# A change to a kernel

A Trainium2 kernel in Tile. Each change is traced through the code before it is run; then its result is given, and at the end why.

## The inputs

From the reference program:

~~~python
D_MODEL = 2048
BATCH = 1
SEQ = 256
DEPTH = 2
NORM_EPS = 1e-6
BLOCK = 128
LRU_WIDTH = 1024
LRU_BLOCKS = 8
LRU_BLOCK_DIM = LRU_WIDTH // LRU_BLOCKS
CONV_WIDTH = 4
LRU_C = 8.0
SWA_Q_HEADS = 16
SWA_KV_HEADS = 2
SWA_HEAD_DIM = 64
SWA_GROUP = SWA_Q_HEADS // SWA_KV_HEADS
SWA_WIDTH = SWA_Q_HEADS * SWA_HEAD_DIM
SWA_KV_WIDTH = SWA_KV_HEADS * SWA_HEAD_DIM
WINDOW = 128
EVEN_SPLITS = [LRU_WIDTH, LRU_WIDTH, SWA_WIDTH, SWA_KV_WIDTH, SWA_KV_WIDTH, SWA_WIDTH]
EVEN_IN = sum(EVEN_SPLITS)
EVEN_MIX = LRU_WIDTH + SWA_WIDTH
MLA_HEADS = 8
MLA_Q_RANK = 768
MLA_KV_RANK = 512
MLA_NOPE = 128
MLA_ROPE = 64
MLA_V = 128
MLA_WIDTH = MLA_HEADS * MLA_V
ROPE_THETA = 10000.0
DIFF_HEADS = 8
DIFF_QK = 64
DIFF_V = 2 * DIFF_QK
DIFF_QK_WIDTH = DIFF_HEADS * 2 * DIFF_QK
DIFF_WIDTH = DIFF_HEADS * DIFF_V
DIFF_LAYER_IDX = 1
DIFF_LAMBDA_INIT = 0.8 - 0.6 * math.exp(-0.3 * DIFF_LAYER_IDX)
ODD_IN = sum(ODD_SPLITS)
ODD_MIX = MLA_WIDTH + DIFF_WIDTH
GRID_W = 64
CTX_LEN = 256
def setup_inputs(seed=0):
    out = dict(first_inputs(seed))
    for name, value in second_inputs(seed + 1).items():
        if name != "x":
            out[name + "_2"] = value
    return out
def setup_inputs(seed=0):
    import zlib
    import numpy as np
    out = dict(_drawn_inputs(seed))
    spreads = {}
    factors = {'l0_gate_x_b': 8.0,
     'l0_gate_a_b': 8.0,
     'l0_sinks': 6.919,
     'l1_q_norm': 8.0,
     'l1_kv_norm': 8.0,
     'l1_lambda_q2': 4.414,
     'l1_lambda_k2': 3.03,
     'l1_subln': 4.736,
     'norm_w_2': 4.799,
     'final_norm_w_2': 2.816}
    for name, (base, spread) in spreads.items():
        noise = np.random.default_rng([zlib.crc32(name.encode()), seed]).standard_normal(out[name].shape)
        drawn = base * np.exp(spread * noise) if base else spread * noise
        out[name] = __import__('jax').numpy.asarray(drawn.astype(out[name].dtype))
    for name, factor in factors.items():
        out[name] = (out[name] * factor).astype(out[name].dtype)
    return out
~~~

## The kernel

This version passes the check below. Parts that the changes do not touch are left out, as marked.

~~~python
import math
import numpy as np
import concourse.bass as bass
import concourse.tile as tile
from concourse import mybir
F32 = mybir.dt.float32
F32R = mybir.dt.float32r
AF = mybir.ActivationFunctionType
ALU = mybir.AluOpType
AX = mybir.AxisListType
T = 256
EPS = 1e-6
NEG = -1.0e30
LAMBDA_INIT = 0.8 - 0.6 * math.exp(-0.3)
PAR = [
    ("g", 32), ("fg", 16), ("cw", 32), ("cb", 8), ("gxb", 8), ("gab", 8), ("lam", 8),
    ("qn", 6), ("kvn", 4), ("subln", 1), ("adab", 96), ("nw", 32), ("odw", 96),
    ("c", 16), ("cc", 16), ("sinks", 16), ("decay", 16),
]
PAR_OFF = {}
_o = 0
for _n, _w in PAR:
    PAR_OFF[_n] = _o
    _o += _w
PAR_W = _o
class Slots:
    def __init__(self, pool, tag, n):
        self.pool, self.tag = pool, tag
        self.free = [f"{tag}{i}" for i in range(n)]
        self.held = {}
        self.count = 0
    def take(self, shape, dt=F32):
        tag = self.free.pop(0)
        self.count += 1
        t = self.pool.tile(shape, dt, tag=tag, name=f"{tag}_{self.count}")
        self.held[id(t)] = (tag, t)
        return t
    def give(self, *tiles):
        for t in tiles:
            self.free.append(self.held.pop(id(t))[0])
class Task:
    def __init__(self, gen, prio):
        self.gen, self.prio, self.done, self.ready = gen, prio, False, 0.0
        self.link = None, 0.0
class Load:
    def __init__(self, k, eng, cost):
        self.k, self.eng, self.cost, self.at = k, eng, cost, 0.0
    def __getattr__(self, name):
        f = getattr(self.eng, name)
        def call(*a, **kw):
            o = kw["out"] if "out" in kw else a[0]
            n = 1
            for d in o.shape[1:]:
                n *= d
            k = self.k
            if k.last is not self:
                if k.last is not None:
                    self.at = max(self.at, k.chain + k.HOP)
                k.last = self
            self.at += self.cost(name, n, kw)
            k.chain = self.at
            return f(*a, **kw)
        return call
def dve_cost(name, n, kw):
    if name in ("tensor_copy", "tensor_scalar", "memset"):
        return 0.08 + n * 0.55e-3
    if name == "reciprocal":
        return 0.08 + n * 6.3e-3
    if name == "tensor_tensor_scan":
        return 0.08 + n * 2.1e-3
    if name in ("reduce_max", "reduce_sum"):
        return 0.08 + 1.05e-3 * (768 if name == "reduce_max" else 512)
    return 0.08 + n * 1.05e-3
def act_cost(name, n, kw):
    return 0.13 + n * 0.8e-3 + (1.3 if kw.get("func") in (AF.Sqrt, AF.Sigmoid) else 0.0)
def pe_cost(name, n, kw):
    if name == "transpose":
        return 0.11
    return max(n, 128) * (0.42e-3 if kw["lhsT"].dtype == F32R else 1.69e-3)
class Op:
    def __init__(self, k, nkt):
        self.k, self.nkt = k, nkt
        self.tiles = {}
    def need(self, kt):
        g = kt // 4
        if g not in self.tiles:
            self.tiles[g] = self.k.get(self.k.S8, [128, 2, 4, T], F32R)
        return self.tiles[g]
    def hi(self, kt):
        return self.tiles[kt // 4][:, 0, kt % 4, :]
    def lo(self, kt):
        return self.tiles[kt // 4][:, 1, kt % 4, :]
    def put(self, kt, z, n=2):
        t = self.need(kt)
        hi = t[:, 0, kt % 4:kt % 4 + n, :]
        self.k.A.copy(hi, z)
        self.k.V.tensor_sub(t[:, 1, kt % 4:kt % 4 + n, :], z, hi.bitcast(F32))
    def free(self):
        self.k.S8.give(*self.tiles.values())
        self.tiles = {}
class Chunk:
    def __init__(self, src, C, KT, banks, pre=None, sub_pre=None, post=None, tail=0):
        self.src, self.C, self.KT, self.banks = src, C, KT, banks
        self.pre, self.sub_pre, self.post, self.tail = pre, sub_pre, post, tail
class Rms:
    def __init__(self, k, acc):
        self.k, self.acc = k, acc
        self.n = 0
        self.ps = None
    def square(self, out, x, cols=None):
        if cols is None:
            self.k.A.activation(out=out, in_=x, func=AF.Square)
        else:
            for i, c in enumerate(cols):
                self.k.A.activation(out=out[:, i, :], in_=x[:, i, :], func=AF.Square, scale=c)
    def add(self, x, cols=None):
        first = self.n == 0
        self.n += 1
        sq = self.acc if first else self.k.ev()
        self.square(sq, x, cols)
        if not first:
            self.k.V.tensor_add(self.acc, self.acc, sq)
    def matmul(self, o, start, stop, n=2):
        for i in range(n):
            self.k.P.matmul(self.ps[:, 0:T], lhsT=self.k.ones, rhs=o[:, i, :], start=start and i == 0, stop=stop and i == n - 1)
    def fold(self):
        self.k.V.tensor_add(self.acc[:, 0, :], self.acc[:, 0, :], self.acc[:, 1, :])
    def sum_acc(self):
        self.ps = self.k.get(self.k.PB, [128, 512])
        self.matmul(self.acc, True, False, 1)
    def last(self, x, cols=None):
        self.lastsq = self.k.ev()
        for i in range(2):
            self.square(self.lastsq[:, i:i + 1, :], x[:, i:i + 1, :], None if cols is None else cols[i:i + 1])
    def sums(self):
        self.matmul(self.lastsq, False, True)
        return self.ps[:, 0:T]
    def rstd(self, out, n):
        self.k.rstd(out, self.sums(), n)
        self.k.PB.give(self.ps)
class Kern:
    LA = 3
    LAH = 4
    SQ = (8, 10, 14, 16)
    L0AH = 4
    TAIL = (1, 2, 1, 2, 3)
    RB = 4
    AHEAD = (3.0, 2.0)
    MARGIN = 0.3
    HOP = 0.0
    def __init__(self, tc, a, out, stop=None):
        self.tc, self.a, self.out, self.stop = tc, a, out, stop
        self.nc = tc.nc
        self.V, self.A, self.P = (
            Load(self, e, c) for e, c in ((tc.nc.vector, dve_cost), (tc.nc.scalar, act_cost), (tc.nc.tensor, pe_cost)))
        self.last, self.chain = None, 0.0
        self.pend = [], []
        self.tasks = []
        self.chunks = []
        self.dq = 0.0
        self.quiet = False
    def spawn(self, gen, prio=0):
        t = Task(gen, prio)
        self.tasks.append(t)
        self.tasks.sort(key=lambda x: x.prio)
        return t
    def ahead(self, prio):
        if self.quiet:
            return -1e9
        return self.AHEAD[0] if prio <= 0 else self.AHEAD[1]
    def round(self, forced=False, upto=99):
        moved = False
        for t in list(self.tasks):
            if t.prio > upto:
                break
            while True:
                if not forced:
                    late = max(self.V.at, self.A.at) - self.P.at
                    if late > self.ahead(t.prio) or t.ready > self.P.at - self.MARGIN:
                        break
                self.last, self.chain = t.link
                try:
                    c = next(t.gen)
                    t.link = self.last, self.chain
                except StopIteration:
                    t.done = True
                    self.tasks.remove(t)
                    moved = True
                    break
                if c is None:
                    break
                moved = True
                if forced or c != "go":
                    t.ready = max(self.chain, c) if c != "go" else 0.0
                    break
        return moved
    def force(self, cond, upto=99):
        while not cond():
            if not self.round(True, upto) and not self.round(True):
                raise RuntimeError("background work is stuck")
    def finish(self, *tasks):
        self.force(lambda: all(t.done for t in tasks), max(t.prio for t in tasks) if tasks else 0)
    def get(self, slots, shape, dt=F32):
        self.force(lambda: slots.free)
        return slots.take(shape, dt)
    def bget(self, slots, n, shape, dt=F32):
        while len(slots.free) < n:
            yield None
        return [slots.take(shape, dt) for _ in range(n)]
    def dma(self, out, in_):
        n = 4
        for d in out.shape:
            n *= d
        self.dq = max(self.dq, self.P.at) + n / 360e3
        self.nc.sync.dma_start(out=out, in_=in_)
        return self.dq + 3.0
    def ev(self):
        return self.evp.tile([128, 2, T], F32, tag="ev", name="ev")
    def add(self, *a, **kw):
        c = Chunk(*a, **kw)
        self.chunks.append(c)
        return c
    def run(self):
        subs, raws, off = [], [], 0
        for c in self.chunks:
            nr = ns = max(1, 1024 // c.C)
            for r0 in range(0, c.KT, nr):
                n = min(nr, c.KT - r0)
                raws.append([c, r0, n, None, off])
                off += 128 * n * c.C
                for s0 in range(r0, r0 + n, ns):
                    m = min(ns, r0 + n - s0)
                    subs.append([c, s0, m, len(raws) - 1, s0 + m == r0 + n, None, 0.0])
        def load(i):
            if i >= len(raws):
                return
            c, r0, n, _, o = raws[i]
            t = self.rawp.tile([128, n, c.C], F32, tag="raw", name="raw")
            self.dma(t.rearrange("p k c -> p (k c)"), self.a["stream"][o:o + 128 * n * c.C].rearrange("(p w) -> p w", p=128))
            raws[i][3] = t
        def split(i):
            if i >= len(subs):
                return
            c, s0, m, r, last = subs[i][:5]
            raw, r0 = raws[r][3], raws[r][1]
            src = raw[:, s0 - r0:s0 - r0 + m, :]
            hi = self.hip.tile([128, m, c.C], F32R, tag="hi", name="hi")
            lo = self.lop.tile([128, m, c.C], F32R, tag="lo", name="lo")
            free = subs[i - self.LA - 1][6] if i > self.LA else 0.0
            self.A.at = max(self.A.at, free)
            self.last = None
            self.A.copy(hi, src)
            self.V.tensor_sub(lo, src, hi.bitcast(F32))
            subs[i][5:7] = [(hi, lo), self.V.at]
            if last:
                load(r + self.RB)
        self.start(load)
        c = subs[0][0]
        c.pre()
        c.sub_pre(-self.L0AH, 2)
        split(0)
        c.sub_pre(-self.L0AH, 4)
        for i in range(1, self.LA):
            split(i)
        done = self.LA
        group = []
        for i in range(len(subs)):
            c, s0, m = subs[i][:3]
            self.cur = (self.chunks.index(c), s0)
            def splits():
                nonlocal done
                while done <= i + self.LA:
                    split(done)
                    done += 1
            if not c.sub_pre and not group:
                splits()
            if s0 == 0 and c.pre and i:
                c.pre()
            if c.sub_pre:
                c.sub_pre(s0, m)
                splits()
            self.last = None
            if s0 == 0:
                c.ps = [self.psp.tile([128, 512], F32, tag="mm", name="mm") for _ in c.banks]
            last = s0 + m == c.KT
            if not group:
                group = [i]
                while c.tail and s0 + c.tail * m >= c.KT and group[-1] + 1 < len(subs) and subs[group[-1] + 1][0] is c:
                    group.append(group[-1] + 1)
                self.P.at = max([self.P.at] + [subs[g][6] for g in group])
                end = subs[group[-1]][1] + subs[group[-1]][2] == c.KT
                for ps, (entries, evac) in zip(c.ps, c.banks):
                    for ei, e in enumerate(entries):
                        for g in group:
                            self.products(c, ps, ei, e, *subs[g][1:3], *subs[g][5])
                    if end:
                        evac(ps)
                        self.last = None
                for g in group:
                    subs[g][6] = self.P.at
            if i == group[-1]:
                group = []
            if last:
                self.last = None
                self.settle()
                self.last = None
                if c.post:
                    c.post()
            self.quiet = c.tail and s0 + 3 * m >= c.KT
            self.round()
        self.force(lambda: not self.tasks)
        self.end()
    @staticmethod
    def wsrc(name, r0, c0, C):
        return name, r0, ((c0, C),)
    def products(self, c, ps, ei, e, s0, m, hi, lo):
        for j in range(m):
            kt = s0 + j
            if e[0] == "S":
                _, c0, op, o0 = e
                w = slice(c0, c0 + 128)
                passes = ((hi[:, j, w], op.hi(kt)), (hi[:, j, w], op.lo(kt)), (lo[:, j, w], op.hi(kt)))
                o = ps[:, o0:o0 + T]
            else:
                _, c0, n, op, tok, o0 = e
                w = slice(c0, c0 + n)
                tk = slice(tok * 128, tok * 128 + 128)
                xh, xl = op.hi(kt)[:, tk], op.lo(kt)[:, tk]
                passes = ((xh, hi[:, j, w]), (xh, lo[:, j, w]), (xl, hi[:, j, w]))
                o = ps[:, o0:o0 + n]
            for pi, (l, r) in enumerate(passes):
                self.P.matmul(
                    o, lhsT=l, rhs=r,
                    start=kt == 0 and ei == 0 and pi == 0,
                    stop=kt == c.KT - 1 and pi == 2,
                    skip_group_check=True,
                )
    def v2(self, ps):
        return ps.rearrange("p (a t) -> p a t", a=2)
    def rstd(self, out, sums, n):
        self.A.activation(out=out, in_=sums, func=AF.Sqrt, scale=1.0 / n, bias=self.eps)
        self.V.reciprocal(out, out)
    def spread(self, out, r):
        for t in range(2):
            self.P.matmul(out[:, t * 128:t * 128 + 128], lhsT=r[:, t:t + 1].to_broadcast([128, 128]), rhs=self.ident, start=True, stop=True)
    def build(self):
        tc = self.tc
        from contextlib import ExitStack
        with ExitStack() as ctx:
            def pool(name, bufs, **kw):
                return ctx.enter_context(tc.tile_pool(name=name, bufs=bufs, **kw))
            PS = bass.MemoryType.PSUM
# ... lines 353 to 365 left out
    def phases(self):
        self.phase_l0()
        if self.stop != "l0":
            self.phase_l1()
            if self.stop != "l1":
                self.phase_e()
                if self.stop != "e":
                    self.phase_o()
    @classmethod
    def plan(cls):
        k = cls.__new__(cls)
        k.V = k.A = k.P = k.nc = k.a = k.stop = None
        k.chunks, k.acol = [], [None] * 3
        k.phases()
        return [(c.src, c.C, c.KT) for c in k.chunks]
    def par(self, name, i=0, n=1):
        o = PAR_OFF[name] + i
        return self.par_t[:, o:o + n]
    def consts(self):
        t = lambda name, shape, dt=F32: self.cp.tile(shape, dt, name=name)
# ... lines 386 to 411 left out
        def load_x(c0, c1):
            for t in range(2):
                nc.sync.dma_start(out=xs[t][:, c0:c1], in_=a["x"][t * 128:(t + 1) * 128, c0:c1])
# ... lines 415 to 428 left out
    def turn(self, kt):
        V, A, P = self.V, self.A, self.P
        while self.turned < min(kt, 16):
# ... lines 432 to 438 left out
            self.turned += 2
            if self.turned in self.SQ:
                i = self.SQ.index(self.turned)
                t, q = i % 2, i // 2
                A.activation(out=self.waste[:, 0:1024], in_=self.xs[t][:, q * 1024:(q + 1) * 1024], func=AF.Square, accum_out=self.sm0[:, 2 * t + q:2 * t + q + 1])
# ... lines 444 to 446 left out
    def first_norm(self):
        V, A, P = self.V, self.A, self.P
# ... lines 449 to 459 left out
    def sqrt_table(self):
        self.A.activation(out=self.junk, in_=self.eps, func=AF.Sqrt)
    def x2(self, kt, n=2):
        return self.xT[kt // 8][:, kt % 8:kt % 8 + n, :]
    def small_setup(self):
        V, A = self.V, self.A
# ... lines 466 to 506 left out
    def make_h(self, op, xof, gcol, rstd, shift=None):
        V, A = self.V, self.A
        st = {"n": 0, "z": {}}
        def first(k):
            z = st["z"][k] = self.ev()
            x = xof(k)
            t = op.need(k)
            for j in range(2):
                V.scalar_tensor_tensor(z[:, j, :], x[:, j, :], gcol(k + j), rstd, op0=ALU.mult, op1=ALU.mult)
            if shift is None:
                A.copy(t[:, 0, k % 4:k % 4 + 2, :], z)
            else:
                for j in range(2):
                    A.activation(out=t[:, 0, (k + j) % 4, :], in_=z[:, j, :], func=AF.Identity, bias=shift(k + j))
        def second(k):
            z, t = st["z"].pop(k), op.need(k)
            hi = t[:, 0, k % 4:k % 4 + 2, :].bitcast(F32)
            lo = t[:, 1, k % 4:k % 4 + 2, :]
            if shift is None:
                V.tensor_sub(lo, z, hi)
            else:
                for j in range(2):
                    V.scalar_tensor_tensor(lo[:, j, :], z[:, j, :], shift(k + j), hi[:, j, :], op0=ALU.add, op1=ALU.subtract)
        def upto(kt):
            while st["n"] < 18 and st["n"] - 2 < kt:
                k = st["n"]
                if k < 16:
                    first(k)
                if k:
                    second(k - 2)
                st["n"] += 2
# ... lines 538 to 540 left out
        def upto(kt):
            while st["n"] < min(kt, 16):
                k = st["n"]
                x, t = self.x2(k), op.need(k)
                for j in range(2):
                    self.A.mul(t[:, 0, (k + j) % 4, :], x[:, j, :], gcol(k + j))
                for j in range(2):
                    hi, lo = t[:, 0, (k + j) % 4, :].bitcast(F32), t[:, 1, (k + j) % 4, :]
                    self.V.scalar_tensor_tensor(lo, x[:, j, :], gcol(k + j), hi, op0=ALU.mult, op1=ALU.subtract)
                st["n"] += 2
        return upto
    def scaled(self, out, ps, n=2):
        r = self.rst[0][:, None, :].to_broadcast([128, 2, T]) if n == 2 else self.rst[0]
        self.V.tensor_tensor(out=out, in0=self.v2(ps) if n == 2 else ps[:, 0:T], in1=r, op=ALU.mult)
    def gate(self, ps, o, op, kt, raw=False, done=None):
        V, A = self.V, self.A
# ... lines 557 to 566 left out
        def second():
            V.scalar_tensor_tensor(z, z, 1.0, o, op0=ALU.add, op1=ALU.mult)
            A.copy(hi, z)
            if done:
                done()
        def third():
            V.tensor_sub(lo, z, hi.bitcast(F32))
        self.pend[0].append(second)
        self.pend[1].append(third)
    def settle(self):
        for fs in self.pend:
            for f in fs:
                f()
            fs.clear()
    def S(self, *cols_ops):
        return [("S", c0, op, i * T) for i, (c0, op) in enumerate(cols_ops)]
    def attn(self, score, mask, scale, sinks, mix, pv, deps=()):
        V, A, P = self.V, self.A, self.P
# ... lines 585 to 643 left out
    def phase_l0(self):
        V, A, P = self.V, self.A, self.P
# ... lines 646 to 650 left out
        def pre0():
            st["make"] = self.make_raw(h, lambda k: self.par("g", k))
            st["lx"] = self.S8.take([128, 8, T])
        def pre_sub(s0, m):
            self.turn(s0 + m + self.L0AH)
            st["make"](s0 + m + self.L0AH)
        def ev_lx(kt):
            def f(ps):
                self.finish(self.norm0)
                self.scaled(st["lx"][:, kt:kt + 2, :], ps)
            return f
# ... lines 662 to 725 left out
        def post_lx0():
            st["lru"] = self.spawn(lru(), -1)
        def post_lx():
            st["lx1"] = True
            self.setup = self.spawn(self.small_setup(), -2)
            self.spawn_ada_first()
            st["q"] = self.get(self.S8, [128, 8, T])
# ... lines 733 to 748 left out
            def score(ps):
                q, k = st["q"], st["kd"][g]
                for o, n in ((0, 128), (128, 256)):
                    for e in range(2):
                        b = slice(64 * e, 64 * e + 64)
                        P.matmul(ps[e][:, o:o + n], lhsT=q[b, j, o:o + 128], rhs=k[b, 0:n], start=True, stop=True)
            def pv(t, ps):
                c = slice(64 * g, 64 * g + 64)
                v = st["vt"]
                for i, o, x in ((0, 0, True), (0, 128, False), (1, 128, True)):
                    for e in range(2):
                        b = slice(64 * e, 64 * e + 64)
                        P.matmul(ps[b, o:o + 128], lhsT=v[:, i, c], rhs=t[:, e, o + 128 * i:o + 128 * i + 128], start=i == 0, stop=x)
# ... lines 762 to 766 left out
        def ev_q(kt):
            def f(ps):
                self.scaled(st["q"][:, kt:kt + 2, :], ps)
                if kt == 0:
                    st["o"] = self.get(self.S8, [128, 8, T])
                    st["swa"] = []
                for j in (kt, kt + 1):
                    st["swa"].append(self.spawn(swa(j)))
            return f
        def ev_lg(kt):
            def f(ps):
                self.finish(st["lru"])
                self.gate(ps, st["hl"][:, kt:kt + 2, :], ya, kt, True, kt == 6 and (lambda: self.S8.give(st["hl"])))
            return f
        def swa_free():
            self.S8.give(st["o"], st["q"])
            self.S4.give(st["kx"])
        def ev_sg(kt):
            def f(ps):
                self.finish(*st["swa"][kt:kt + 2])
                self.gate(ps, st["o"][:, kt:kt + 2, :], ya, 8 + kt, True, kt == 6 and swa_free)
            return f
        def two(c0, k0, ev, op, **kw):
            self.add(self.wsrc(w, 0, c0 + k0 * 128, 512), 512, 16,
                     [(self.S((0, op), (128, op)), ev(k0)), (self.S((256, op), (384, op)), ev(k0 + 2))], **kw)
# ... lines 792 to 838 left out
    def phase_l1(self):
        V, A, P = self.V, self.A, self.P
# ... lines 841 to 845 left out
        def pre0():
            st["norm"] = self.spawn(norm(), -3)
            st["cq"] = self.S8.take([128, 6, T])
            st["ckv"] = self.S8.take([128, 4, T])
            st["rq"], st["rkv"] = Rms(self, self.acc[0]), Rms(self, self.acc[1])
# ... lines 851 to 865 left out
        def ev_c(name, kt, rms, last):
            def f(ps):
                self.finish(st["norm"])
                x = st[name][:, kt:kt + 2, :]
                self.scaled(x, ps)
                (st[rms].last if last else st[rms].add)(x)
            return f
        def swap_rope(dst, raw, cos, sin, quads):
            t = self.ev()
            for s, d, n in quads:
                V.tensor_tensor(out=t[d:d + n, 0, :], in0=raw[s:s + n], in1=sin[s:s + n], op=ALU.mult)
            V.tensor_tensor(out=dst, in0=raw, in1=cos, op=ALU.mult)
            V.tensor_add(dst, dst, t[:, 0, :])
        QUADS = [(0, 32, 32), (32, 0, 32), (64, 96, 32), (96, 64, 32)]
        def ev_kr(ps):
            q = st["qrx"]
            raw = self.ev()
            self.scaled(raw[:, 0, :], ps, 1)
            swap_rope(q[:, 4, :], raw[:, 0, :], q[:, 5, :], q[:, 6, :], QUADS)
# ... lines 885 to 904 left out
            def f():
                st["n" + name] = self.spawn(task(), -2)
            return f
        def ev_qn(hp):
            def f(ps):
                if hp == 0:
                    st["qn"] = self.get(self.S8, [128, 8, T])
                A.copy(st["qn"][:, 2 * hp:2 * hp + 2, :], self.v2(ps))
            return f
        def ev_qr(hp):
            def f(ps):
                q = st["qrx"]
                raw = self.ev()
                A.copy(raw[:, 0, :], ps[:, 0:T])
                swap_rope(q[:, hp, :], raw[:, 0, :], q[:, 5, :], q[:, 6, :], QUADS)
            return f
        def ev_kn(hp):
            def f(ps):
                if hp == 0:
                    st["kn"] = self.get(self.S8, [128, 8, T])
                A.copy(st["kn"][:, 2 * hp:2 * hp + 2, :], self.v2(ps))
            return f
        def mla(hp):
            def score(ps):
                qn, kn, q = st["qn"], st["kn"], st["qrx"]
                for o, n in ((0, 128), (128, 256)):
                    for e in range(2):
                        hd = 2 * hp + e
                        P.matmul(ps[e][:, o:o + n], lhsT=qn[:, hd, o:o + 128], rhs=kn[:, hd, 0:n], start=True, stop=False)
                    for e in range(2):
                        b = slice(64 * e, 64 * e + 64)
                        P.matmul(ps[e][:, o:o + n], lhsT=q[b, hp, o:o + 128], rhs=q[b, 4, 0:n], start=False, stop=True)
            def pv(t, ps):
                v = st["v"]
                for e in range(2):
                    c = slice((2 * hp + e) * 128, (2 * hp + e) * 128 + 128)
                    o = e * T
                    P.matmul(ps[:, o:o + 128], lhsT=v[:, 0, c], rhs=t[:, e, 0:128], start=True, stop=True)
                    P.matmul(ps[:, o + 128:o + 256], lhsT=v[:, 0, c], rhs=t[:, e, 128:256], start=True, stop=False)
                    P.matmul(ps[:, o + 128:o + 256], lhsT=v[:, 1, c], rhs=t[:, e, 256:384], start=False, stop=True)
# ... lines 945 to 951 left out
        def ev_v(hp):
            def f(ps):
                if hp == 0:
                    st["v"] = self.get(self.S8, [128, 2, 1024])
                    st["oc"] = self.get(self.S8, [128, 8, T])
                    st["mla"] = []
                A.copy(st["v"][:, :, hp * 256:hp * 256 + 256], self.v2(ps))
                st["mla"].append(self.spawn(mla(hp)))
            return f
        def ev_dv(tok, c):
            def f(ps):
                if (tok, c) == (0, 0):
                    st["dv"] = self.get(self.S8, [128, 2, 1024])
                A.mul(st["dv"][:, tok, c * 512:c * 512 + 512], ps, st["rt"][:, tok:tok + 1])
                if (tok, c) == (1, 1):
                    self.SM.give(st["rt"])
            return f
        def ev_d(name, kt):
            def f(ps):
                if kt == 0:
                    st[name] = self.get(self.S8, [128, 8, T])
                self.scaled(st[name][:, kt:kt + 2, :], ps)
            return f
# ... lines 975 to 979 left out
                def score(ps):
                    q, k = st["dq"], st["dk"]
                    for o, n in ((0, 128), (128, 256)):
                        for e in range(2):
                            b = slice(64 * e, 64 * e + 64)
                            P.matmul(ps[e][:, o:o + n], lhsT=q[b, hd, o:o + 128], rhs=k[b, hd, 0:n], start=True, stop=True)
                def pv(t, ps):
                    v = st["dv"]
                    c = slice(hd * 128, hd * 128 + 128)
                    P.matmul(ps[:, 0:128], lhsT=t[:, 0, 0:128], rhs=v[:, 0, c], start=True, stop=True)
                    P.matmul(ps[:, 128:256], lhsT=t[:, 0, 128:256], rhs=v[:, 0, c], start=True, stop=False)
                    P.matmul(ps[:, 128:256], lhsT=t[:, 0, 256:384], rhs=v[:, 1, c], start=False, stop=True)
# ... lines 992 to 1012 left out
        def ev_dk(kt):
            g = ev_d("dk", kt)
            def f(ps):
                g(ps)
                if kt == 0:
                    st["od"] = self.get(self.S8, [128, 8, T])
                    st["diff"] = []
                st["diff"].append(self.spawn(diff(kt // 2)))
            return f
        def ev_mg(kt):
            def f(ps):
                self.finish(*st["mla"])
                self.gate(ps, st["oc"][:, kt:kt + 2, :], y, kt, True, kt == 6 and (lambda: self.S8.give(st["oc"])))
            return f
        def ev_dg(kt):
            def f(ps):
                self.finish(st["diff"][kt // 2])
                self.gate(ps, st["od"][:, kt:kt + 2, :], y, 8 + kt, True,
                          kt == 6 and (lambda: self.S8.give(st["dq"], st["dk"], st["dv"], st["od"])))
            return f
        def dv(c):
            add(src(w, 0, 4416 + c * 512, 512), 512, 16, [([("M", 0, 512, h, t, 0)], ev_dv(t, c)) for t in range(2)])
        S = self.S
        add, src = self.add, self.wsrc
        def tables():
            q = st["qrx"] = self.get(self.S8, [128, 7, T])
            self.nc.sync.dma_start(out=q[:, 5:7, :], in_=a["c_rope1"].rearrange("p (a t) -> p a t", a=2))
            self.spawn(self.lambdas(), prio=1)
# ... lines 1041 to 1069 left out
        def post_out0():
            self.ctx_t = self.spawn(self.ctx_norm(), prio=1)
        self.chunks[n0].post = post_out0
    def ctx_src(self, q):
        return self.a["ctx_2"][:, q * 512:(q + 1) * 512].rearrange("(t p) c -> p t c", p=128)
    def ctx_norm(self):
        V, A = self.V, self.A
# ... lines 1077 to 1088 left out
    def lambdas(self):
        V, A = self.V, self.A
# ... lines 1091 to 1101 left out
    def phase_e(self):
        V, A, P = self.V, self.A, self.P
# ... lines 1104 to 1133 left out
        def post0():
            st["x1"] = self.spawn(x1())
            self.ada_t1 = self.spawn(self.ada_all([(0, c, (0,)) for c in range(8, 12)] + [(1, c, (0,)) for c in range(8)]), prio=5)
        def x1():
            V.reciprocal(self.rst[0], self.rst[0])
            yield 0
            for kt in range(0, 16, 2):
                x = self.x2(kt)
                for j in range(2):
                    V.scalar_tensor_tensor(x[:, j, :], x[:, j, :], self.par("fg", kt + j), self.rst[0], op0=ALU.mult, op1=ALU.mult)
                yield 0
        def ev_u(G, tok):
            def f(ps):
                if tok == 0:
                    st["u", G] = self.get(self.S4, [128, 2, 512])
                A.copy(st["u", G][:, tok, :], ps)
            return f
        def ev_gb(G, kt):
            def f(ps):
                if kt == 0:
                    st["sg", G] = self.get(self.S4, [128, 4, T])
                p = self.v2(ps)
                o = st["sg", G][:, kt:kt + 2, :]
                A.activation(out=o, in_=p, func=AF.Tanh, scale=0.5)
                V.scalar_tensor_tensor(o, o, 1.0, p, op0=ALU.add, op1=ALU.mult)
                if kt == 2:
                    st["four"].append(self.spawn(fourier(G)))
            return f
# ... lines 1162 to 1208 left out
        def pre_outb():
            self.finish(st["x1"], *st["four"])
            st["hc"] = self.spawn(make_hc(), prio=-1)
# ... lines 1212 to 1215 left out
            def fetch(q):
                (z,) = yield from self.bget(self.S4, 1, [128, 2, 512])
                tiles[q] = z, self.dma(z, self.ctx_src(q))
# ... lines 1219 to 1242 left out
        def pre_2():
            self.finish(st["hc"])
            self.xd = self.dram.tile([2, 128, 8 * T], F32, name="xd")
            for i in range(2):
                self.nc.sync.dma_start(out=self.xd[i], in_=self.xT[i].rearrange("p k t -> p (k t)"))
            self.S8.give(*self.xT)
            tab = st["tab2"] = self.get(self.S4, [128, 896])
            self.nc.sync.dma_start(out=tab, in_=a["c_ret"])
            st["ret"] = []
        def ev_qk(p, i):
            def f(ps):
                if i == 0:
                    st["qk", p] = self.get(self.S8, [128, 6, T])
                dst = st["qk", p][:, 2 * i:2 * i + 2, :]
                if i == 0:
                    A.copy(dst, self.v2(ps))
                else:
                    A.mul(dst, self.v2(ps), 128 ** -0.5)
            return f
        def ev_vv(p, i):
            def f(ps):
                if i == 0:
                    st["v", p] = self.get(self.S8, [128, 4, 512])
                A.copy(st["v", p][:, i, :], ps)
                if i == 3:
                    st["ret"].append(self.spawn(retention(p)))
            return f
        def retention(p):
# ... lines 1271 to 1287 left out
            R = tab[:, 0:384]
# ... lines 1289 to 1343 left out
        def ev_ga(p, i):
            def f(ps):
                self.finish(st["ret"][p])
                self.gate(ps, st["o", p][:, i], ya, 4 * p + 2 * i, False, i == 1 and (lambda: self.S4.give(st["o", p])))
            return f
        def pre_outa():
            hc_h_free()
            self.xT = [self.get(self.S8, [128, 8, T]) for _ in range(2)]
            for i in range(2):
                self.nc.sync.dma_start(out=self.xT[i].rearrange("p k t -> p (k t)"), in_=self.xd[i])
            self.S4.give(st["tab2"])
        def hc_h_free():
            h.free()
# ... lines 1357 to 1365 left out
        def ga(p):
            add(src(w, 0, 4096 + 512 * p, 512), 512, 16, [(S((0, h), (128, h)), ev_ga(p, 0)), (S((256, h), (384, h)), ev_ga(p, 1))])
# ... lines 1368 to 1379 left out
    def phase_o(self):
        V, A, P = self.V, self.A, self.P
# ... lines 1382 to 1386 left out
        def pre0():
            self.finish(self.ada_t1)
            V.scalar_tensor_tensor(ac[2], self.ada[1, 0][:, 1, :], 1.0, self.par("nw", 16, 16), op0=ALU.add, op1=ALU.mult)
            self.rmss[0].rstd(self.rst[0], 2048)
            st["make"] = self.make_h(h, self.x2, lambda k: ac[2][:, k:k + 1], self.rst[0], shift=lambda k: self.ada[1, 0][:, 0, k:k + 1])
        def post0():
            self.ada_t2 = self.spawn(gate_row(), prio=5)
        def gate_row():
            for c in range(4):
                yield from self.ada_gen(1, 8 + c, (0,), self.row_end(c))
        def ev_cg(b, kt):
            def f(ps):
                if kt == 0:
                    st["c", b] = self.get(self.S4, [128, 4, T])
                    st["z", b] = self.get(self.S4, [128, 4, T])
                A.copy(st["z", b][:, kt:kt + 2, :], self.v2(ps))
            return f
        def ev_xt(b, kt):
            def f(ps):
                zz = st["z", b][:, kt:kt + 2, :]
                V.tensor_tensor(out=zz, in0=self.v2(ps), in1=zz, op=ALU.mult)
                cw = lambda i, j: self.par("odw", 32 * i + 4 * b + j)
                for j in range(kt, kt + 2):
                    A.mul(st["c", b][:, j, :], st["z", b][:, j, :], cw(1, j))
                for j in range(kt, kt + 2):
                    z, c = (st[n, b][:, j, :].rearrange("p (r w) -> p r w", w=64) for n in "zc")
                    V.scalar_tensor_tensor(c[:, :, 1:], z[:, :, :63], cw(0, j), c[:, :, 1:], op0=ALU.mult, op1=ALU.add)
                    V.scalar_tensor_tensor(c[:, :, :63], z[:, :, 1:], cw(2, j), c[:, :, :63], op0=ALU.mult, op1=ALU.add)
                if kt == 2:
                    self.S4.give(st["z", b])
            return f
        def ev_bg(b, kt):
            def f(ps):
                c = st["c", b][:, kt:kt + 2, :]
                V.tensor_tensor(out=c, in0=self.v2(ps), in1=c, op=ALU.mult)
            return f
        def ev_g(b, kt):
            def f(ps):
                self.gate(ps, st["c", b][:, kt:kt + 2, :], y, 4 * b + kt, False, kt == 2 and (lambda: self.S4.give(st["c", b])))
            return f
        def to_tokens():
            xt = st["xtok"]
            for t in range(2):
                for q in range(4):
                    (ps,) = yield from self.bget(self.PB, 1, [128, 512])
                    for j in range(4):
                        P.transpose(ps[:, j * 128:j * 128 + 128], self.x2(4 * q + j, 1)[:, 0, t * 128:t * 128 + 128], self.ident)
                    yield 0
                    A.copy(xt[t][:, q * 512:q * 512 + 512], ps)
                    self.PB.give(ps)
            self.S8.give(*self.xT)
            yield 0
        def pre_out():
            h.free()
            st["fw"] = self.get(self.S8, [128, 2048])
            self.nc.sync.dma_start(out=st["fw"], in_=a["fw"])
            st["xtok"] = [self.get(self.S8, [128, 2048]) for _ in range(2)]
            st["tok"] = self.spawn(to_tokens())
            st["ss"] = self.SM.take([128, 32])
# ... lines 1446 to 1493 left out
    def ada_gen(self, l, chunk, vecs, end=None):
        V, P = self.V, self.P
# ... lines 1496 to 1532 left out
    def ada_pe(self, l, chunk):
        V, A, P = self.V, self.A, self.P
# ... lines 1535 to 1568 left out
    def ada_first(self):
        while not self.setup.done:
            yield None
        for c in range(8):
            yield from self.ada_pe(0, c)
    def ada_all(self, jobs):
        for l, chunk, vecs in jobs:
            yield from self.ada_gen(l, chunk, vecs)
    def spawn_ada_first(self):
        self.ada_t0 = self.spawn(self.ada_first(), prio=5)
    def dump(self):
        self.nc.sync.dma_start(out=self.out.rearrange("(k p) t -> p k t", p=128)[:, 0:8], in_=self.xT[0])
        self.nc.sync.dma_start(out=self.out.rearrange("(k p) t -> p k t", p=128)[:, 8:16], in_=self.xT[1])
    def end(self):
        if self.stop:
            self.dump()
# ... lines 1585 to 1609 left out
def pack(i):
    f = np.float32
    cols = lambda v: np.asarray(v, f).reshape(-1, 128).T
    rep = lambda v: np.broadcast_to(np.asarray(v, f).reshape(1, -1), (128, np.asarray(v).size))
    parts = {
        "g": cols(i["norm_gains"]), "fg": cols(i["final_norm_gain"]), "cw": cols(i["l0_conv_w"]), "cb": cols(i["l0_conv_b"]),
        "gxb": cols(i["l0_gate_x_b"]), "gab": cols(i["l0_gate_a_b"]), "lam": cols(i["l0_lru_lambda"]),
        "qn": cols(i["l1_q_norm"]), "kvn": cols(i["l1_kv_norm"]), "subln": cols(i["l1_subln"]),
        "adab": cols(i["ada_b_2"]), "nw": cols(i["norm_w_2"]), "odw": cols(i["conv_w_2"]),
        "c": cols(i["c_2"]), "cc": cols(i["c_ctx_2"]), "sinks": rep(i["l0_sinks"]), "decay": rep(i["ret_decay_logit_2"]),
    }
    return np.ascontiguousarray(np.concatenate([parts[n] for n, _ in PAR], 1))
def stream(i):
    out = []
    for (name, r0, parts), C, KT in Kern.plan():
        w = np.asarray(i[name])
        w = w.reshape(w.shape[-2:])[r0:r0 + 128 * KT]
        w = np.concatenate([w[:, c0:c0 + n] for c0, n in parts], 1).reshape(KT, 128, C)
        nr = max(1, 1024 // C)
        for k in range(0, KT, nr):
            out.append(w[k:k + nr].transpose(1, 0, 2).reshape(-1))
    return np.concatenate(out)
# ... lines 1632 to 1651 left out
def kernel(**inputs):
# ... lines 1653 to 1657 left out
    for n, v in host.items():
        feed["in_" + n] = v
        aps[n] = nc.dram_tensor("in_" + n, v.shape, F32, kind="ExternalInput").ap()
    out = nc.dram_tensor("out", (T, 2048), F32, kind="ExternalOutput").ap()
# ... lines 1662 to 1666 left out
~~~

## The check

Each version is built for the chip and then run in the instruction-level simulator with its race detector on. The run must end, and the outputs must be finite and agree with the reference within bounds. A version can fail by a data race, a semaphore race, a deadlock, NaN or inf, wrong values, a read of memory that it has not written, or a refusal by the build. The simulator fills memory that was never written with NaN and refuses most reads of bytes that still belong to an earlier tile. Tile gives a tile its slot at its first write; tiles of one tag take their slots in the order in which the code first writes them, while other ready work may be reordered; a deadlock over slots is found when the kernel is built. The race detector takes semaphore waits and drains, with what follows from them, as order. Queue order serves between TensorE's matmuls and transposes, except in the row-tile case below; on another engine it does not order a compute instruction's write after an earlier compute instruction's read, whatever the distance. It also counts as data races, when nothing orders them, two engines on one PSUM bank and 32-partition quadrant, reads included; two matmuls from different row tiles of one tiling mode into one bank and quadrant; and two Pool instructions in which different Q7 cores both read or both write the same 16 partitions, the cores being counted from each operand's start partition. A wait on an engine's compute instruction covers its earlier compute instructions. Most reads of SBUF or PSUM bytes last written under another tensor's name are refused, padding included.

## Change 1, to the kernel above

~~~diff
--- before.py
+++ after.py
@@ -141,7 +141,7 @@
 class Kern:
     LA = 3
     LAH = 4
-    SQ = (8, 10, 14, 16)
+    SQ = (8, 8, 16, 16)
     L0AH = 4
     TAIL = (1, 2, 1, 2, 3)
     RB = 4
~~~

### Trace

1. The diff has one hunk. `SQ = (8, 10, 14, 16)` becomes `SQ = (8, 8, 16, 16)` in class `Kern`. It touches the points in `turn` at which a ScalarE activation reads half a row of `self.xs[t]`, writes `self.waste[:, 0:1024]` and accumulates into one column of `self.sm0`. No pool, tag, bank, shape or semaphore line is altered.

2. Which calls drive `turn`? `run` calls `c.sub_pre(-self.L0AH, 2)`, then `c.sub_pre(-self.L0AH, 4)`, and later `c.sub_pre(s0, m)`. `pre_sub` calls `self.turn(s0 + m + self.L0AH)`. With `L0AH = 4` the first two calls give `turn(2)` and `turn(4)`. The layer-0 chunks printed in `two` have C = 512 and KT = 16, so `ns = 1024 // 512 = 2` and m = 2. If the first chunk has that shape, the calls go on with 6, 8, 10 and so up to the cap in `min(kt, 16)`. Both 8 and 16 are reached, so the new thresholds are not skipped.

3. The loop counter: `while self.turned < min(kt, 16)` with `self.turned += 2`. From a start of 0 (the setting line is left out) the values after the increment are 2, 4, 6, 8, 10, 12, 14, 16, each met once. The printed test is `if self.turned in self.SQ`, an `if` and not a loop over matching entries.

4. Old version by hand, with `i = self.SQ.index(self.turned)` and `t, q = i % 2, i // 2`:
   turned 8: i = 0, t = 0, q = 0, column `2 * t + q` = 0, source `xs[0][:, 0:1024]`.
   turned 10: i = 1, t = 1, q = 0, column 2, source `xs[1][:, 0:1024]`.
   turned 14: i = 2, t = 0, q = 1, column 1, source `xs[0][:, 1024:2048]`.
   turned 16: i = 3, t = 1, q = 1, column 3, source `xs[1][:, 1024:2048]`.
   All four columns of `sm0` are written.

5. New version by hand. Turned 8: membership holds and `index(8)` on `(8, 8, 16, 16)` returns the first position, i = 0, column 0. Turned 10, 12 and 14: not in the tuple, nothing issued. Turned 16: `index(16)` returns 2, so t = 0, q = 1, column 1. Indices 1 and 3 are never returned. Two activations are issued where there were four, and columns 2 and 3 of `sm0` get no write from this line.

6. Does a second entry with the same value get its turn through another trip? After turned = 8 the next trip has 10, and after 16 the `while` ends because `min(kt, 16)` is at most 16. A value never recurs, so the duplicates are dead entries.

7. Who else could write columns 2 and 3? The allocation of `sm0` and lines 444 to 446 are left out, as is the body of `first_norm`. No printed line besides the activation names `sm0`. A memset there would have been needless in the passing version, which fills all four columns by `accum_out`. With a memset the result would instead be a zero sum of squares for tokens 128 to 255.

8. Who reads them? The squares go to `self.waste`, so the only useful product is the four partial sums, two halves for each of two token blocks. `ev_lx` runs `self.finish(self.norm0)` and then `self.scaled(..., ps)`, which multiplies by `self.rst[0]` over all `T = 256` tokens. The norm of tokens 128 to 255 needs columns 2 and 3. `first_norm` must read them somewhere in its left-out lines to form that factor; exactly which instruction does so is not visible.

9. Is the read possibly saved by earlier contents? A partly written tile keeps bytes nobody wrote under this name. If the slot is fresh, those bytes are the never-written fill; if it was used before, they belong to another tile. Either way the first read in the norm takes bytes with no writer, ahead of any output.

10. Remaining places: the two surviving activations both write `waste` on ScalarE, as before, with fewer accesses and a longer distance. At turned = 16 the read of `xs[0][:, 1024:2048]` comes one trip later than at 14. Dependencies are derived from the accesses, so the later read gets its waits from Tile. No new operand appears, and fewer instructions cannot add slot demand. No race, build refusal or deadlock follows from the printed lines.

11. Weighing: the certain fault is that `sm0[:, 2:4]` has no writer because `index` returns the first of equal entries. It is met in the first norm of layer 0. The forecast is a read of memory never written; reported differently it would show as NaN in the rstd, and with an unseen memset as wrong values for the second token block.

Verdict before the run: it reads memory that it has not written, or goes out of bounds (chance of passing: 3 in 100).

### Result

The version read memory that it had not written, or went out of bounds.

~~~text
RuntimeError: Attempt to read data for sbuf tensor sm0_1_140 (id: 40) accessed memory that's partially uninitialized
~~~

## Trying a fix

Step 5 found this fault: the message's `sm0_1_140` is likely the tile behind `self.sm0`, partially uninitialized because columns 2 and 3 get no write. The repair must issue every entry of `SQ` equal to `self.turned`, keeping the paired points 8 and 16.

~~~diff
--- before.py
+++ after.py
@@ -439,7 +439,7 @@
             self.turned += 2
             if self.turned in self.SQ:
-                i = self.SQ.index(self.turned)
-                t, q = i % 2, i // 2
-                A.activation(out=self.waste[:, 0:1024], in_=self.xs[t][:, q * 1024:(q + 1) * 1024], func=AF.Square, accum_out=self.sm0[:, 2 * t + q:2 * t + q + 1])
+                for i in [n for n, s in enumerate(self.SQ) if s == self.turned]:
+                    t, q = i % 2, i // 2
+                    A.activation(out=self.waste[:, 0:1024], in_=self.xs[t][:, q * 1024:(q + 1) * 1024], func=AF.Square, accum_out=self.sm0[:, 2 * t + q:2 * t + q + 1])
             if self.turned == 16:
                 self.S8.give(self.waste, *self.xs)
~~~

At 8 the loop gives i = 0, 1 and at 16 it gives 2, 3, so columns 0, 2, 1 and 3 of `sm0` are all written. Afterwards i is 1 or 3, which suits a left-out test for the last entry. The risk is that lines 444 to 446 do work for each i, which would now miss 0 and 2. Two adjacent writes of `waste` get their order from Tile. No slot is added, so passing is likely. Chance of passing: 88 in 100.

The patched version passed the check.

The run confirms that giving every index its activation cures the fault; the patched version was not run on a chip. It keeps the paired points 8 and 16 and adds no order beyond what the two extra accesses need. It gives up nothing of the change. The try was wrong to call lines 444 to 446 all left out: its diff prints the first two. `if self.turned == 16:` tests the counter and not i, and `self.S8.give(self.waste, *self.xs)` runs once, after the loop over i. Only line 446 stays unseen; that it does no work for each i is a guess, though the pass speaks against harm there. No other printed line uses `SQ.index`.

## Why change 1 failed

The deciding rule is that of `index`: it returns the first equal entry, so under the test `if self.turned in self.SQ` one counter value can serve one index only. It comes from the printed lines of `turn`. Before the change the distinct entries of `(8, 10, 14, 16)` protected them.

A chip would be harmed: nothing would compute the sums for tokens 128 to 255, so their norm would be taken from leftover SBUF bytes. This is inferred from the printed activation and the message; the lines of `first_norm` that read the sums are left out, and nothing was run on a chip.

The trace in hindsight. The forecast was right, and step 5 decided it. Recounted, steps 2 to 6 hold. The message settles the doubt of step 7, a possible memset of `sm0` in left-out lines: a full one would have left nothing uninitialized. It also settles step 11's alternatives of NaN or wrong values as the first report. Step 8 rested on the left-out body of `first_norm` for the reader, and steps 2 and 3 on an assumed first chunk shape and a start of 0. The trace named no second fault, and the patched version showed none.

To carry over. When a tuple of trigger points is changed and its entries are looked up with `index`, check that they are distinct, or that the code walks all equal entries, and that each is a value the counter takes; then list which accumulator columns get a writer.
